# A change to a kernel

A Trainium2 kernel in raw Bass. Each change is traced through the code before it is run; then its result is given, and at the end why.

## The inputs

From the reference program:

~~~python
D_MODEL = 1024
BATCH = 1
SEQ = 256
DEPTH = 2
N_META = 16
BLOCK = 128
PAD = BLOCK - N_META
ROPE_THETA = 10000.0
NORM_EPS = 1e-6
MASK_VALUE = -1e30
MLA_HEADS = 8
MLA_Q_LORA = 256
MLA_KV_LORA = 128
MLA_NOPE = 64
MLA_ROPE = 32
MLA_V = 64
MLA_QK = MLA_NOPE + MLA_ROPE
SB_HEADS = 8
SB_HEAD_DIM = 64
DIFF_HEADS = 4
DIFF_HEAD_DIM = 64
DIFF_V_DIM = 2 * DIFF_HEAD_DIM
N_BRANCHES = 3
MLA_OUT = MLA_HEADS * MLA_V
SB_OUT = SB_HEADS * SB_HEAD_DIM
DIFF_QK = DIFF_HEADS * 2 * DIFF_HEAD_DIM
DIFF_OUT = DIFF_HEADS * DIFF_V_DIM
BRANCH_WIDTH = MLA_OUT + SB_OUT + DIFF_OUT
D_FF = 4 * D_MODEL
IN_SIZES = (MLA_Q_LORA, MLA_KV_LORA, MLA_ROPE,
            SB_OUT, SB_OUT, SB_OUT,
            DIFF_QK, DIFF_QK, DIFF_OUT,
            N_BRANCHES * D_MODEL)
IN_COLS = sum(IN_SIZES)
MOBA_HEAD_DIM = 128
MOBA_HEADS = D_MODEL // (2 * MOBA_HEAD_DIM)
MOBA_BLOCK = 256
MOBA_TOPK = 3
MOBA_QBLOCK = 32
GLA_DV = 128
GLA_HEADS = D_MODEL // (2 * GLA_DV)
GLA_DK = GLA_DV // 2
def setup_inputs(seed=0):
    out = dict(first_inputs(seed))
    for name, value in second_inputs(seed + 1).items():
        if name != "x":
            out[name + "_2"] = value
    return out
def setup_inputs(seed=0):
    import zlib
    import numpy as np
    out = dict(_drawn_inputs(seed))
    spreads = {}
    factors = {'mla_cq_norm_g': 8.0,
     'mla_ckv_norm_g': 6.136,
     'mla_q_norm_g': 8.0,
     'mla_k_norm_g': 7.693,
     'diff_q_norm_g': 3.447,
     'diff_k_norm_g': 3.57,
     'diff_out_norm_g': 3.11,
     'gate_b': 6.011,
     'rpe_bias_2': 10.772,
     'ev_gk_b_2': 8.0,
     'ev_norm_2': 27.923,
     'od_a_log_2': 3.989,
     'od_norm_2': 34.313}
    for name, (base, spread) in spreads.items():
        noise = np.random.default_rng([zlib.crc32(name.encode()), seed]).standard_normal(out[name].shape)
        drawn = base * np.exp(spread * noise) if base else spread * noise
        out[name] = __import__('jax').numpy.asarray(drawn.astype(out[name].dtype))
    for name, factor in factors.items():
        out[name] = (out[name] * factor).astype(out[name].dtype)
    return out
~~~

## The kernel

This version passes the check below. Parts that the changes do not touch are left out, as marked.

~~~python
import math
from contextlib import contextmanager
import numpy as np
import concourse.bass as bass
from concourse import mybir
F32 = mybir.dt.float32
ALU = mybir.AluOpType
ACT = mybir.ActivationFunctionType
AX = mybir.AxisListType.X
P = 128
D = 1024
DC = D // P
# ... lines 13 to 15 left out
DEPTH = 2
# ... lines 17 to 32 left out
CAP = 64
NOV = SEQ * TOPK // (CAP + 1) + 1
# ... lines 35 to 49 left out
def shape_constants():
# ... lines 51 to 88 left out
    c["before"] = i[:, None] < i[None]
# ... lines 90 to 94 left out
    at, out = 0, {}
# ... lines 96 to 99 left out
CONST_W = [("ident", P), ("ones", P), ("causal_add", SW), ("strict_neg", SW), ("strict_add", SW), ("scan_keep", SW),
           ("mla_cos", 48), ("mla_sin", 48), ("df_cos", 96), ("df_sin", 96), ("mb_add", 384), ("cum", P),
           ("chunk_ones", P), ("strictT", P), ("levelT", 6 * P), ("gla_causalT", CH), ("gla_keep", SEQ),
           ("bucket_rev", 512), ("before", P), ("iota", SEQ), ("token", 2), ("entry", NOV)]
# ... lines 104 to 111 left out
def dense_parts():
    def wide(name, index, c0, n, rows=D, step=256, r0=0):
        return [(name, index, r0, rows, c0 + s * step, step) for s in range(n)]
    parts = []
    for L in range(DEPTH):
# ... lines 117 to 128 left out
    shared = [wide(f"sh_w_{n}_2", L, 0, 1) if n != "down" else wide("sh_w_down_2", L, 0, 1, 256, D)
              for L in range(DEPTH) for n in ("gate", "up", "down")]
# ... lines 131 to 143 left out
        self.sem, self.n, self.known = nc.alloc_semaphore(name), 0, known.get(name, {})
        self.at, self.turns, self.loop = {}, {}, None
    def up(self, instruction, *what):
        instruction.then_inc(self.sem, 1)
        self.n += 1
        if what:
            self.at[what] = self.n
        return self.n
    def mark(self, *what):
        self.at[what] = self.n
# ... lines 154 to 158 left out
        what, i = self.loop
# ... lines 160 to 178 left out
def build(nc, io, out_ap, known):
    te, ve, ac, po, sp = nc.tensor, nc.vector, nc.scalar, nc.gpsimd, nc.sync
    sb = nc.alloc_sbuf_tensor
    PS = nc.alloc_psum_tensor("PS", [P, 8, 512], F32)
# ... lines 183 to 195 left out
    AR = sb("AR", [P, ARENA_N], F32)
# ... lines 197 to 233 left out
    def ps(*what):
        return PS[:, bank_of.get(what, 0), :]
    ident, ones = cst("ident"), cst("ones")
    ONE = EPSC[:, 2:3]
    S = SEQ
# ... lines 239 to 306 left out
    M_M8, M_RP, M_Y = ar.get(2, 8), ar.get(2, 72), ar.get(2, D)
# ... lines 308 to 311 left out
    M_HT, M_EX, M_XG, M_XT = ar.get(2, D), ar.get(2, 2, S), ar.get(DC, P), ar.get(D)
    M_PM, M_PWT, M_IW = ar.get(2, 2, CAP), ar.get(2, P), ar.get(NENT // 2 + 2, 3)
    M_IX = sb("IX", [P, 2], mybir.dt.uint32)
    M_NUM = ar.get(SEQ)
    tokens = [nc.dram_tensor(f"tokens{L}", (SEQ, D), F32, kind="Internal").ap() for L in range(DEPTH)]
    tokens_stored = [nc.alloc_semaphore(f"tokens_stored{L}") for L in range(DEPTH)]
    numbered = [nc.alloc_semaphore(f"numbered{L}") for L in range(DEPTH)]
    first_numbered = [nc.alloc_semaphore(f"first_numbered{L}") for L in range(DEPTH)]
    tokens_landed = [nc.alloc_semaphore(f"tokens_landed{L}") for L in range(DEPTH)]
    M_HB, M_YE, M_HM = ar.get(2, P), ar.get(2, 512), ar.get(256)
    M_MEM, M_ENT = ar.get(NOV, NE), ar.get(NOV)
    M_T1, M_FP, M_RP1, M_EID = ar.get(NOV, NE), ar.get(NE), ar.get(2, NE), ar.get(4 + NOV)
    B_GU, B_X, B_D = 4, 5, (6, 7)
# ... lines 325 to 329 left out
    def repeat(engine, done, n, *what):
        before = done.n
# ... lines 332 to 335 left out
        done.turns[what] = done.n - before
        if isinstance(n, int):
            done.n = before + n * done.turns[what]
    def tensor_program():
        PE, VE, AC = PES[0], VES[0], ACS[0]
# ... lines 341 to 344 left out
        def mm(out, lhsT, rhs, start=True, stop=True):
            return te.matmul(out, lhsT, rhs, start=start, stop=stop, skip_group_check=True)
# ... lines 347 to 349 left out
        def bank(what, *readers):
# ... lines 351 to 359 left out
            return PS[:, b, :]
# ... lines 361 to 374 left out
        def feature_steps(what, src, kc, width, n_slots, readers, fresh=None):
# ... lines 376 to 388 left out
        def token_steps(what, src, kc, tiles, n_slots, readers, step=256):
# ... lines 390 to 430 left out
        def first_layer(L):
# ... lines 432 to 568 left out
            with repeat(te, PE, 4, "ff1", L) as i:
                for s in range(4):
                    te.wait_ge(dense.ready[(n0 + s) % 4], 16 * ((n0 + s) // 4 + 1) + 16 * i)
                    slot = dense.slot(n0 + s, DC, 256)
                    for j in range(2):
                        b = 2 * s + j
                        te.wait_ge(VE.sem, VE.of("ff1 squared", L, b) - per + per * i)
                        if b == 2:
                            te.wait_ge(VE.sem, VE.of("ff1 ada", L) - per + per * i)
                            ada_sum(PS[:, b, T:T + 6], ("ff1 ada sums", L))
                        PE.up(sum_k(PS[:, b, lo:T], [slot[:, k, j * P:(j + 1) * P] for k in range(DC)],
# ... lines 580 to 588 left out
            with repeat(te, PE, 4, "ff2", L) as i:
                te.wait_ge(VE.sem, VE.of("ff2 added", L) - per + per * i)
                for s in range(4):
                    te.wait_ge(dense.ready[(n0 + s) % 4], 16 * ((n0 + s) // 4 + 1) + 16 * i)
                    slot = dense.slot(n0 + s, DC, 256)
                    for j in range(2):
                        for k in range(DC):
                            m = mm(PS[:, j, lo:T], slot[:, k, j * P:(j + 1) * P], F[:, 8 * s + k, lo:T],
                                   start=s == 0 and k == 0, stop=s == 3 and k == 7)
                    PE.up(m, "ff2 used", L, s)
                    if s == 0:
                        ada_sum(PS[:, 2, 0:6], ("ff2 ada sums", L))
# ... lines 601 to 799 left out
                        o = bank(("vn", t, r, q), VE)[r0:r0 + 64, :]
                        for h in range(4):
                            j = 4 * q + h
                            mm(o[:, h * P:(h + 1) * P], TT[:, j, r0:r0 + 64], VB[:, j, :], start=True, stop=False)
                            m = mm(o[:, h * P:(h + 1) * P], KCT[:, j, r0:r0 + 64], O_STATE[:, j, :], start=False, stop=True)
                        PE.up(m, "vn", t, r, q)
                    te.wait_ge(VE.sem, VE.of("vn", t, r, 1))
                    o = bank(("odd o", t, r), AC)
                    for j in range(8):
                        mm(o[:, j * CH:(j + 1) * CH], O_STATE[:, j, :], O_QC[:, j, t * P + r0:t * P + r0 + CH], start=True, stop=False)
                        m = mm(o[:, j * CH:(j + 1) * CH], VN[:, j, :], DT[:, j, r0:r0 + CH], start=False, stop=True)
                    PE.up(m, "odd o", t, r)
                    os = [bank(("kv", t, r, q), VE) for q in range(2)]
                    for j in range(8):
                        m = mm(os[j // 4][:, (j % 4) * P:(j % 4 + 1) * P], KEND[r0:r0 + 64, j, :], VN[r0:r0 + 64, j, :])
                    PE.up(m, "kv", t, r)
            run(norm_heads(("odd",), 2, [O_MIX[:, 0:4, :], O_MIX[:, 4:8, :]]))
            te.wait_ge(VE.sem, VE.of("odd mix"))
            layer_norm("odd ln", ("odd out",), feature_steps(("odd out",), O_MIX, DC, S, 4, lambda j: VE))
        def moe_layer(L):
            ring = experts[L]
            o = [bank(("router", L, t), AC) for t in range(2)]
            for k in range(DC):
                te.wait_ge(VE.sem, VE.of("moe h", L, k))
                for t in range(2):
                    m = mm(o[t][:, 0:NE], H[:, k, t * P:(t + 1) * P], RTR[:, L, k, :], start=k == 0, stop=k == DC - 1)
            PE.up(m, "router", L)
            held.extend((4, 5))
            for t in range(2):
                for q in range(2):
                    what = ("ht", L, t, q)
                    o = bank(what, AC)
                    for c in range(4):
                        m = transposed(o[:, c * P:(c + 1) * P], H[:, 4 * q + c, t * P:(t + 1) * P])
                    PE.up(m, *what)
            for bk in (4, 5):
                for done, label in owed[bk]:
                    te.wait_ge(done.sem, done.of(*label))
                owed[bk] = []
                slot = take(DC, 256)
                for f in range(2):
                    m = sum_k(PS[:, bk, f * S:(f + 1) * S], [slot[:, k, f * P:(f + 1) * P] for k in range(DC)],
                              [H[:, k, 0:S] for k in range(DC)])
                PE.up(m, "shared gate up", L, bk)
                used()
            te.wait_ge(VE.sem, VE.of("sel", L))
            o = bank(("ranks", L), VE)
            mm(o[:, 0:NE], cst("before"), M_SEL[:, 0, :])
            mm(o[:, NE:2 * NE], cst("before"), M_SEL[:, 1, :], stop=False)
            mm(o[:, NE:2 * NE], ones, M_SEL[:, 0, :], start=False)
            mm(o[:, 2 * NE:3 * NE], ones, M_SEL[:, 0, :], stop=False)
            PE.up(mm(o[:, 2 * NE:3 * NE], ones, M_SEL[:, 1, :], start=False), "ranks", L)
            held.clear()
            for b in range(8):
                for done, label in owed[b]:
                    te.wait_ge(done.sem, done.of(*label))
                owed[b] = []
            def numbers(p, *label):
                for t in range(2):
                    m = mm(PS[:, B_D[1], 0:3], M_PM[:, t], M_WA[:, t, bass.ds(p, 1), :], start=t == 0, stop=t == 1)
                PE.up(m, *label)
            te.wait_ge(VE.sem, VE.of("chosen 0", L))
            numbers(0, "numbers 0", L)
            te.wait_ge(VE.sem, VE.of("shared hidden", L))
            slot = take(2, D)
            for q in range(2):
                for t in range(2):
                    m = sum_k(PS[:, 2 * t + q, :], [M_EX[:, 1, k, t * P:(t + 1) * P] for k in range(2)],
                              [slot[:, k, 512 * q:512 * q + 512] for k in range(2)])
            PE.up(m, "shared down", L)
            used()
            def gather(half, what):
                for c in range(4):
                    m = transposed(PS[:, B_X, c * P:(c + 1) * P], M_XT[:, (4 * half + c) * P:(4 * half + c + 1) * P])
                PE.up(m, *what)
            def gate_up(slots, what):
                for g in range(2):
                    w = [slots(2 * g + e, DC, 256) for e in range(2)]
                    for k in range(DC):
                        for e in range(2):
# ... lines 880 to 893 stand in the diff
                PE.up(m, *what, q)
            def turn_hidden(what):
                for f in range(2):
                    m = transposed(PS[:, B_D[0], f * P:(f + 1) * P], M_HM[:, f * P:(f + 1) * P])
                PE.up(m, *what)
            def landed(first):
                def of(j, k, w):
                    te.wait_ge(*ring.landed(first + j))
                    return ring.slot(first + j, k, w)
                return of
            def landed_in(first, i):
                def of(j, k, w):
                    sem, count = ring.landed(first + j)
                    te.wait_ge(sem, count + 16 * i)
# ... lines 908 to 935 stand in the diff
            gather(0, ("first x0", L))
            te.wait_ge(AC.sem, AC.of("first x0", L))
            gather(1, ("first x1", L))
            static = lambda done, label: done.of(*label)
            pair(("pair", L, 0), 0, landed(0), 32, False, static)
            for p in range(1, STATIC):
                pair(("pair", L, p), p, landed(6 * p - 2), 16 * (p + 2), True, static)
            n0 = 6 * STATIC - 2
            with repeat(te, PE, NE // 2 - 1 - STATIC, "pairs", L) as i:
                pair(("pairs", L), i + STATIC, landed_in(n0, i), 16 * (STATIC + 2) + 16 * i, True,
                     lambda done, label: done.of(*label) + done.turns_of("pairs", L) * i)
            PE.mark("before more", L)
            turns = te.value_load(NTI[0:1, L:L + 1], min_val=1, max_val=1 + NOV // 2)
            with repeat(te, PE, turns, "more", L) as i:
                pair(("more", L), i + (NE // 2 - 1), landed_in(n0 + 6 * (NE // 2 - 1 - STATIC), i), 16 * (NE // 2 + 1) + 16 * i, True,
                     lambda done, label: done.of(*label) + done.turns_of("more", L) * i)
            te.wait_ge(VE.sem, VE.of("before more", L) + VE.turns_of("more", L) * turns)
            te.wait_ge(AC.sem, AC.of("before more", L) + AC.turns_of("more", L) * turns)
            return turns
        def moe_end(L, turns):
            ring = tails[L]
            def slots(j, k, w):
                te.wait_ge(ring[j], 16)
                return WM[:, 4 + j, 0:k * w].rearrange("p (k w) -> p k w", k=k)
            te.wait_ge(VE.sem, VE.of("last weights", L))
            w = [slots(e, 2, D) for e in range(2)]
            for q in range(2):
                for f in range(2):
                    for e in range(2):
                        m = mm(PS[e * CAP:(e + 1) * CAP, B_D[q], :], M_HB[:, f, e * CAP:(e + 1) * CAP],
                               w[e][:, f, 512 * q:512 * q + 512], start=f == 0, stop=f == 1)
                PE.up(m, "last down", L, q)
            te.wait_ge(tokens_landed[L], 16 * (NE // 2 + 1) + 16 * turns)
            for q in range(2):
                te.wait_ge(VE.sem, VE.of("last ye", L, q))
                for t in range(2):
                    m = mm(PS[:, 2 * t + q, :], M_PWT[:, t, :], M_YE[:, q, :], start=False, stop=False)
                PE.up(m, "summed", L, q)
            for b in range(8):
                owed[b] = []
            te.wait_ge(VE.sem, VE.of("y", L, 0))
            te.wait_ge(AC.sem, AC.of("y", L, 1))
            te.wait_ge(VE.sem, VE.of("y", L, 2))
            te.wait_ge(AC.sem, AC.of("y", L, 3))
            def y_turned():
                for c in range(DC):
                    o = bank(("yt", L, c), VE)
                    for t in range(2):
                        m = transposed(o[:, t * P:(t + 1) * P], M_Y[:, t, c * P:(c + 1) * P])
                    PE.up(m, "yt", L, c)
                    yield
            layer_norm(("ffn ln", L), ("yt", L), y_turned())
        te.wait_ge(first_loads, 64)
        te.wait_ge(VE.sem, VE.of("acc zeroed"))
        for L in range(DEPTH):
            first_layer(L)
        te.wait_ge(VE.sem, VE.of("ff2 ends", DEPTH - 1))
        ada_sum(PS[:, 0, 0:6], ("last ada sums",))
        te.wait_ge(VE.sem, VE.of("modulations"))
        te.wait_ge(later_loads, 64)
        even_mixer()
        turns = moe_layer(0)
        PE, VE, AC = PES[1], VES[1], ACS[1]
        moe_end(0, turns)
        odd_mixer()
        turns = moe_layer(1)
        PE, VE, AC = PES[2], VES[2], ACS[2]
        moe_end(1, turns)
    def vector_program():
        PE, VE, AC = PES[0], VES[0], ACS[0]
        def own():
            ve.wait_ge(VE.sem, VE.so_far())
        def copy(what, dst, src):
            ve.wait_ge(PE.sem, PE.of(*what))
            VE.up(ve.tensor_copy(dst, src), *what)
        def rms_apply(what, dst, src, n, width, gain):
            ve.wait_ge(AC.sem, AC.of(*what, "scale"))
            for j in range(n):
                VE.up(ve.scalar_tensor_tensor(dst[:, j, :], src[:, j, :], gain(j), ST[:, 0:width], ALU.mult, ALU.mult))
        def even_steps(what, n, dst):
# ... lines 1016 to 1025 left out
        def norm_rope(what, TMt, gain, d, nope, cos, sin, work, L):
# ... lines 1027 to 1037 left out
            x1, x2 = TMt[:, :, :, nope:nope + hf], TMt[:, :, :, nope + hf:d]
# ... lines 1039 to 1045 left out
            VE.up(ve.tensor_tensor(t4[0], x1, cb, ALU.mult))
            VE.up(ve.tensor_tensor(t4[1], x2, sbn, ALU.mult))
            VE.up(ve.tensor_tensor(t4[2], x1, sbn, ALU.mult))
            own()
            VE.up(ve.tensor_tensor(x1, t4[0], t4[1], ALU.subtract))
# ... lines 1051 to 1080 left out
        def first_layer(L):
# ... lines 1082 to 1228 left out
            with repeat(ve, VE, 4, "ff1", L) as i:
                for b in range(8):
# ... lines 1231 to 1233 left out
                    if b == 2:
                        ve.wait_ge(PE.sem, PE.of("ff1 ada sums", L) + PE.turns_of("ff1", L) * i)
                        VE.up(ada_out(PS[:, b, T:T + 6], bass.ds(i * 6 + 48 * L, 6)))
# ... lines 1237 to 1241 left out
            with repeat(ve, VE, 4, "ff2", L) as i:
                ve.wait_ge(PE.sem, PE.of("ff2 ada sums", L) + PE.turns_of("ff2", L) * i)
                VE.up(ada_out(PS[:, 2, 0:6], bass.ds(i * 6 + 48 * L + 24, 6)))
# ... lines 1245 to 1248 left out
                for j in range(2):
                    x = X[:, bass.ds(i * 2 + j, 1), lo:T]
                    VE.up(ve.tensor_tensor(x, x, PS[:, j:j + 1, lo:T], ALU.add), "ff2 added", L)
# ... lines 1252 to 1272 left out
        def layer_norm(what, finish):
            ve.wait_ge(PE.sem, PE.of(what, "sums"))
            own()
            for c in range(DC):
                VE.up(ve.scalar_tensor_tensor(X2[:, c, :], ps(what, "sums")[:, 0:S], -1.0 / D, X2[:, c, :], ALU.mult, ALU.add),
# ... lines 1278 to 1544 left out
        def moe_layer(L):
# ... lines 1546 to 1600 left out
            VE.up(ve.tensor_copy(M_CNT, ps("ranks", L)[:, 2 * NE:3 * NE]), "ranks", L)
            VE.up(ve.memset(M_ONES, 1.0))
            VE.up(ve.tensor_scalar(M_NUM, cst("iota"), -float(OUTSIDE), None, ALU.add))
            own()
            VE.up(ve.tensor_scalar(M_XE, M_CNT, float(CAP), None, ALU.is_gt))
            for q in (2, 3):
                VE.up(ve.tensor_scalar(M_FROM, M_CNT, float(q * CAP), None, ALU.is_gt))
                own()
                VE.up(ve.tensor_tensor(M_XE, M_XE, M_FROM, ALU.add))
                own()
            VE.up(ve.tensor_tensor_scan(M_FROM, M_ONES, M_XE, 0.0, ALU.mult, ALU.add))
            own()
            VE.up(ve.tensor_scalar(M_EVEN, cst("entry")[:, 0:NOV:2], M_FROM[:, NE - 1:NE], None, ALU.is_lt))
            own()
            VE.up(ve.tensor_reduce(M_NT[:, 0:1], M_EVEN, AX, ALU.add))
            own()
            VE.up(ve.tensor_scalar(M_NT[:, 1:2], M_NT[:, 0:1], 1.0, None, ALU.add))
            own()
            VE.up(ve.tensor_copy(NTI[:, L:L + 1], M_NT[:, 1:2]), "turns", L)
            def choose(p, *label):
                VE.up(ve.tensor_tensor(M_PM, cst("iota")[:, 0:CAP].unsqueeze(1).unsqueeze(1).broadcast_to([P, 2, 2, CAP]),
                                       M_RK[:, :, bass.ds(p * 2, 2)].unsqueeze(3).broadcast_to([P, 2, 2, CAP]), ALU.is_equal), *label)
            def numbers(p, column, made, *label):
                o = PS[:, B_D[1], 0:3]
                ve.tensor_scalar(M_IX[:, column:column + 1], o[:, 0:1], float(OUTSIDE), None, ALU.add).then_inc(made, 1)
                VE.up(ve.tensor_copy(M_IW[:, bass.ds(p, 1), :], o), *label)
            choose(0, "chosen 0", L)
            ex, hb = M_EX[:, 0], M_EX[:, 1]
            gp = PS[:, 4, :].rearrange("p (f s) -> p f s", f=2)
            up = PS[:, 5, :].rearrange("p (f s) -> p f s", f=2)
            ve.wait_ge(AC.sem, AC.of("shared sigmoid", L))
            VE.up(ve.tensor_tensor(ex, ex, gp, ALU.mult))
            own()
            ve.wait_ge(PE.sem, PE.of("shared gate up", L, 5))
            VE.up(ve.tensor_tensor(hb, ex, up, ALU.mult), "shared hidden", L)
            ve.wait_ge(PE.sem, PE.of("numbers 0", L))
            numbers(0, 0, first_numbered[L], "numbers 0", L)
            choose(1, "chosen 1", L)
            ve.wait_ge(PE.sem, PE.of("numbers 1", L))
            numbers(1, 1, first_numbered[L], "numbers 1", L)
            ent = cst("entry")
            grid = [P, NOV, NE]
            jb = ent.unsqueeze(2).broadcast_to(grid)
            def entries():
                VE.up(ve.tensor_tensor(M_FP, M_FROM, M_XE, ALU.subtract))
                VE.up(ve.tensor_scalar(M_RP1, rk, 1.0, None, ALU.add))
                VE.up(ve.tensor_tensor(M_MEM, jb, M_FROM.unsqueeze(1).broadcast_to(grid), ALU.is_lt))
                own()
                VE.up(ve.tensor_tensor(M_T1, jb, M_FP.unsqueeze(1).broadcast_to(grid), ALU.is_lt))
                own()
                VE.up(ve.tensor_tensor(M_MEM, M_MEM, M_T1, ALU.subtract))
                own()
                yield
                def of_entry(out, values):
                    VE.up(ve.tensor_tensor(M_T1, M_MEM, values.unsqueeze(1).broadcast_to(grid), ALU.mult))
                    own()
                    sums = M_T1 if len(out.shape) == 2 else M_T1.rearrange("p (a b) e -> p a b e", b=2)
                    VE.up(ve.tensor_reduce(out, sums, AX, ALU.add))
                    own()
                of_entry(M_ENT, M_FP)
                VE.up(ve.tensor_tensor(M_ENT, M_ENT, ent, ALU.subtract))
                own()
                VE.up(ve.tensor_scalar(M_ENT, M_ENT, -1.0, float(CAP), ALU.add, ALU.mult))
                yield
                for t in range(2):
                    more = M_RK[:, t, NE:NENT]
                    of_entry(more, M_RP1[:, t])
                    VE.up(ve.tensor_tensor(more, more, M_ENT, ALU.add))
                    own()
                    VE.up(ve.tensor_scalar(more, more, -1.0, None, ALU.add))
                    of_entry(M_WA[:, t, NE // 2:NENT // 2, 1:3], M_WT[:, t])
                    yield
                of_entry(M_EID[:, 4:4 + NOV], cst("iota")[:, 0:NE])
                for j in range(4):
                    VE.up(ve.memset(M_EID[:, j:j + 1], float(NE - 4 + j)))
                own()
                VE.up(ve.tensor_copy(EIDI[:, L, :], M_EID), "entries", L)
            def weights_turned(p):
                for q in range(2):
                    half = slice(CAP * q, CAP * q + CAP)
# ... lines 1681 to 1687 stand in the diff
                choose(p + 2, *what, "chosen")
                ve.wait_ge(AC.sem, at(AC, what + ("sigmoid",)))
# ... lines 1690 to 1701 stand in the diff
            for p in range(STATIC):
                pair(("pair", L, p), p, p > 0, static)
                own()
                advance(more_entries, 1)
            run(more_entries)
            own()
            with repeat(ve, VE, NE // 2 - 1 - STATIC, "pairs", L) as i:
                pair(("pairs", L), i + STATIC, True, lambda done, label: done.of(*label) + done.turns_of("pairs", L) * i)
            VE.mark("before more", L)
            turns = ve.value_load(NTI[0:1, L:L + 1], min_val=1, max_val=1 + NOV // 2)
            with repeat(ve, VE, turns, "more", L) as i:
                pair(("more", L), i + (NE // 2 - 1), True, lambda done, label: done.of(*label) + done.turns_of("more", L) * i)
            ve.wait_ge(PE.sem, PE.of("before more", L) + PE.turns_of("more", L) * turns)
            ve.wait_ge(AC.sem, AC.of("before more", L) + AC.turns_of("more", L) * turns)
            return lambda: weights_turned(turns + (NE // 2 - 2))
        def moe_end(L, last_weights):
            last_weights()
            VE.mark("last weights", L)
            for q in range(2):
                ve.wait_ge(PE.sem, PE.of("last down", L, q))
                VE.up(ve.tensor_copy(M_YE[:, q, :], PS[:, B_D[q], :]), "last ye", L, q)
            ve.wait_ge(PE.sem, PE.of("summed", L, 1))
            for t in range(2):
                VE.up(ve.tensor_copy(M_Y[:, t, 0:512], PS[:, 2 * t, :]), "y", L, 2 * t)
            for c in range(DC):
                ve.wait_ge(PE.sem, PE.of("yt", L, c))
                VE.up(ve.scalar_tensor_tensor(X2[:, c, :], ps("yt", L, c)[:, 0:S], MOD[:, L, 40 + c:41 + c], X2[:, c, :], ALU.mult, ALU.add),
                      "yt", L, c)
            if L < DEPTH - 1:
                layer_norm(("ffn ln", L), modulated(1, "odd h"))
                scaled_and_shifted("ffn", L)
            else:
                layer_norm(("ffn ln", L), lambda c: VE.up(
                    ve.tensor_scalar(X2[:, c, :], X2[:, c, :], col("ln_ffn_g_2", 8 * L + c), col("ln_ffn_b_2", 8 * L + c), ALU.mult, ALU.add),
                    "finished", c))
        ve.wait_ge(first_loads, 64)
        VE.up(ve.memset(EPSC[:, 0:1], EPS))
        VE.up(ve.memset(EPSC[:, 1:2], LN_EPS))
        VE.up(ve.memset(EPSC[:, 2:3], 1.0))
        VE.up(ve.memset(EPSC[:, 3:4], 0.0), "eps")
        ve.wait_ge(AC.sem, AC.of("c sigmoid"))
        c_in = COLS[:, COL_AT["c_2"][0]:COL_AT["c_2"][0] + DC]
        VE.up(ve.tensor_tensor(CA[:], CA[:], c_in, ALU.mult))
        VE.up(ve.memset(ACC, 0.0), "acc zeroed")
        own()
        for L in range(DEPTH):
            first_layer(L)
        ve.wait_ge(PE.sem, PE.of("last ada sums"))
        VE.up(ada_out(PS[:, 0, 0:6], slice(96, 102)))
        own()
        for L in range(DEPTH):
            for q in (1, 4):
                VE.up(ve.tensor_scalar(MOD[:, L, 8 * q:8 * q + 8], MOD[:, L, 8 * q:8 * q + 8], 1.0, None, ALU.add))
        ve.wait_ge(later_loads, 64)
        x_moved = AR[:, 0:DC * S].rearrange("p (a b) -> p a b", a=DC)
        VE.up(ve.tensor_copy(x_moved, X[:, :, META:T]))
        own()
        VE.up(ve.tensor_copy(X2, x_moved), "modulations")
        own()
        even_mixer()
        last_weights = moe_layer(0)
        PE, VE, AC = PES[1], VES[1], ACS[1]
        moe_end(0, last_weights)
        odd_mixer()
        last_weights = moe_layer(1)
        PE, VE, AC = PES[2], VES[2], ACS[2]
        moe_end(1, last_weights)
    def scalar_program():
        PE, VE, AC = PES[0], VES[0], ACS[0]
        Copy, Exp, Ln, Square, Abs, Sigmoid = ACT.Copy, ACT.Exp, ACT.Ln, ACT.Square, ACT.Abs, ACT.Sigmoid
        def own():
            if AC.n:
                ac.wait_ge(AC.sem, AC.so_far())
        def act(dst, src, f, bias=0.0, scale=1.0):
            return ac.activation(dst, src, f, bias=bias, scale=scale)
        def copy(what, dst, src):
            ac.wait_ge(PE.sem, PE.of(*what))
            AC.up(act(dst, src, Copy), *what)
        def inverse_root(what, sums, width, n):
            ac.wait_ge(PE.sem, PE.of(*sums))
# ... lines 1782 to 1799 left out
        def norm_rope(what, TMt, d, work, L, between=iter(())):
# ... lines 1801 to 1822 left out
        def first_layer(L):
# ... lines 1824 to 1827 left out
            inverse_root(("x", L), ("x square sums", L), T, D)
# ... lines 1829 to 1928 left out
            inverse_root(("x2", L), ("x2 square sums", L), T - lo, D)
            per = VE.turns_of("ff1", L)
            with repeat(ac, AC, 4, "ff1", L) as i:
                for b in range(8):
                    ac.wait_ge(PE.sem, PE.of("ff1", L, b) + PE.turns_of("ff1", L) * i)
                    ac.wait_ge(VE.sem, VE.of("ff1 squared", L, b) - per + per * i)
                    AC.up(act(RL[:, b:b + 1, lo:T], PS[:, b:b + 1, lo:T], ACT.Relu), "ff1 relu", L, b)
        def layer_norm(what):
# ... lines 1937 to 1940 left out
            AC.up(act(ST[:, 0:S], ps(what, "square sums")[:, 0:S], Ln, EPSC[:, 1:2], 1.0 / D), what, "square sums")
# ... lines 1942 to 2070 left out
        def moe_layer(L):
# ... lines 2072 to 2079 left out
            AC.up(act(M_EX[:, 0], PS[:, 4, :].rearrange("p (f s) -> p f s", f=2), Sigmoid), "shared sigmoid", L)
            def x_half(half, label, count):
                ac.wait_ge(PE.sem, count)
                AC.up(act(M_XG[:, 4 * half:4 * half + 4, :], PS[:, B_X, :].rearrange("p (c s) -> p c s", c=4), Copy), *label)
            x_half(0, ("first x0", L), PE.of("first x0", L))
            x_half(1, ("first x1", L), PE.of("first x1", L))
            def pair(what, at):
                AC.at[what + ("x1 read before",)] = AC.n - (0 if what == ("pair", L, 0) else 1)
                AC.at[what + ("turned before",)] = AC.n
                ac.wait_ge(PE.sem, at(PE, what + ("gu", 1)))
                AC.up(act(M_HM, PS[:, B_GU, 0:256], Sigmoid), *what, "sigmoid")
                x_half(0, what + ("x0",), at(PE, what + ("x0",)))
                x_half(1, what + ("x1",), at(PE, what + ("x1",)))
                ac.wait_ge(PE.sem, at(PE, what + ("hb",)))
                AC.up(act(M_HB, PS[:, B_D[0], 0:2 * P].rearrange("p (f s) -> p f s", f=2), Copy), *what, "hb")
# ... lines 2095 to 2099 left out
            AC.mark("before more", L)
# ... lines 2101 to 2104 left out
            ac.wait_ge(PE.sem, PE.of("before more", L) + PE.turns_of("more", L) * turns)
            ac.wait_ge(VE.sem, VE.of("before more", L) + VE.turns_of("more", L) * turns)
        def moe_end(L):
            ac.wait_ge(PE.sem, PE.of("summed", L, 1))
            for t in range(2):
                AC.up(act(M_Y[:, t, 512:1024], PS[:, 2 * t + 1, :], Copy), "y", L, 2 * t + 1)
# ... lines 2111 to 2126 left out
        for L in range(DEPTH):
# ... lines 2128 to 2131 left out
        PE, VE, AC = PES[1], VES[1], ACS[1]
# ... lines 2133 to 2135 left out
        PE, VE, AC = PES[2], VES[2], ACS[2]
        moe_end(1)
    def gpsimd_program():
        PE, VE, AC = PES[0], VES[0], ACS[0]
        for L in range(DEPTH):
# ... lines 2141 to 2156 left out
        def moe_layer(L):
# ... lines 2158 to 2164 left out
            def fetch(column):
                po.indirect_dma_start(M_XT, None, tokens[L],
                                      bass.IndirectOffsetOnAxis(M_IX[:, column:column + 1], 0), bounds_check=SEQ - 1,
                                      oob_is_err=False).then_inc(tokens_landed[L], 16)
            def numbers_made():
                po.wait_ge(numbered[L], 1)
                po.sem_clear(numbered[L])
# ... lines 2172 to 2174 left out
            po.wait_ge(PE.sem, PE.of("first x1", L))
# ... lines 2176 to 2184 left out
        for L in range(DEPTH):
# ... lines 2186 to 2273 left out
        for L in range(DEPTH):
# ... lines 2275 to 2297 left out
def kernel(**inputs):
# ... lines 2299 to 2310 left out
    arrays["experts"] = np.stack([[[slot_of(get[f"moe_w_{n}_2"][L, e]) for n in ("gate", "up", "down")] for e in range(NE)]
# ... lines 2312 to 2324 left out
    return np.ascontiguousarray(y.transpose(2, 1, 0).reshape(1, SEQ, D))
~~~

## The check

Each version is built for the chip and then run in the instruction-level simulator with its race detector on. The run must end, and the outputs must be finite and agree with the reference within bounds. A version can fail by a data race, a semaphore race, a deadlock, NaN or inf, wrong values, a read of memory that it has not written, or a refusal by the build. The simulator fills memory that was never written with NaN and refuses most reads of bytes that still belong to an earlier tile. The race detector takes semaphore waits and drains, with what follows from them, as order. Queue order serves between TensorE's matmuls and transposes, except in the row-tile case below; on another engine it does not order a compute instruction's write after an earlier compute instruction's read, whatever the distance. It also counts as data races, when nothing orders them, two engines on one PSUM bank and 32-partition quadrant, reads included; two matmuls from different row tiles of one tiling mode into one bank and quadrant; and two Pool instructions in which different Q7 cores both read or both write the same 16 partitions, the cores being counted from each operand's start partition. A wait on an engine's compute instruction covers its earlier compute instructions. Most reads of SBUF or PSUM bytes last written under another tensor's name are refused, padding included.

## Change 1, to the kernel above

~~~diff
--- before.py
+++ after.py
@@ -880,14 +880,12 @@
                             m = mm(PS[e * CAP:(e + 1) * CAP, B_GU, g * 256:(g + 1) * 256], M_XG[:, k, e * CAP:(e + 1) * CAP],
                                    w[e][:, k, :], start=k == 0, stop=k == DC - 1)
                     PE.up(m, *what, g)
-            def down(slots, what):
-                w = [slots(e, 2, D) for e in range(2)]
-                for q in range(2):
-                    for f in range(2):
-                        for e in range(2):
-                            m = mm(PS[e * CAP:(e + 1) * CAP, B_D[q], :], M_HB[:, f, e * CAP:(e + 1) * CAP],
-                                   w[e][:, f, 512 * q:512 * q + 512], start=f == 0, stop=f == 1)
-                    PE.up(m, *what, q)
+            def down(q, w, what):
+                for f in range(2):
+                    for e in range(2):
+                        m = mm(PS[e * CAP:(e + 1) * CAP, B_D[q], :], M_HB[:, f, e * CAP:(e + 1) * CAP],
+                               w[e][:, f, 512 * q:512 * q + 512], start=f == 0, stop=f == 1)
+                PE.up(m, *what, q)
             def add_up(q, what):
                 for t in range(2):
                     m = mm(PS[:, 2 * t + q, :], M_PWT[:, t, :], M_YE[:, q, :], start=False, stop=False)
@@ -908,28 +906,29 @@
                     return ring.slot(first + j, k, w)
                 return of
             def pair(what, p, slots, landings, before, at):
-                PE.at[what + ("added before",)] = PE.n - 1
+                PE.at[what + ("added before",)] = PE.n
                 te.wait_ge(AC.sem, at(AC, what + ("x1 read before",)))
                 gate_up(lambda j, k, w: slots(j, k, w), what + ("gu",))
+                te.wait_ge(tokens_landed[L], landings)
+                gather(0, what + ("x0",))
+                te.wait_ge(VE.sem, at(VE, what + ("chosen",)))
+                numbers(p + 2, *what, "numbers")
+                w = [slots(4 + e, 2, D) for e in range(2)] if before else None
                 if before:
                     te.wait_ge(AC.sem, at(AC, what + ("turned before",)))
-                    te.wait_ge(VE.sem, at(VE, what + ("numbers before",)))
-                    down(lambda j, k, w: slots(4 + j, k, w), what + ("d",))
-                te.wait_ge(tokens_landed[L], landings)
-                gather(0, what + ("x0",))
+                    down(0, w, what + ("d",))
+                te.wait_ge(AC.sem, at(AC, what + ("x0",)))
+                gather(1, what + ("x1",))
                 if before:
+                    te.wait_ge(VE.sem, at(VE, what + ("numbers",)))
+                    down(1, w, what + ("d",))
                     te.wait_ge(VE.sem, at(VE, what + ("ye", 0)))
                     add_up(0, what + ("added",))
-                te.wait_ge(AC.sem, at(AC, what + ("x0",)))
-                gather(1, what + ("x1",))
-                te.wait_ge(VE.sem, at(VE, what + ("chosen",)))
+                te.wait_ge(VE.sem, at(VE, what + ("hidden",)))
+                turn_hidden(what + ("hb",))
                 if before:
                     te.wait_ge(VE.sem, at(VE, what + ("ye", 1)))
-                numbers(p + 2, *what, "numbers")
-                if before:
                     add_up(1, what + ("added",))
-                te.wait_ge(VE.sem, at(VE, what + ("hidden",)))
-                turn_hidden(what + ("hb",))
             te.wait_ge(VE.sem, VE.of("chosen 1", L))
             numbers(1, "numbers 1", L)
             te.wait_ge(tokens_landed[L], 16)
@@ -1681,7 +1680,6 @@
                     VE.up(ve.tensor_scalar(M_PWT[half].rearrange("p t s -> p (t s)"), M_NUM[half], M_IW[half, bass.ds(p, 1), 0],
                                            M_IW[half, bass.ds(p, 1), 1 + q], ALU.is_equal, ALU.mult))
             def pair(what, p, before, at):
-                VE.at[what + ("numbers before",)] = VE.n
                 if before:
                     ve.wait_ge(PE.sem, at(PE, what + ("added before",)))
                     weights_turned(p - 1)
@@ -1690,12 +1688,12 @@
                 VE.up(ve.tensor_tensor(M_HM, M_HM, PS[:, B_GU, 0:256], ALU.mult))
                 own()
                 VE.up(ve.tensor_tensor(M_HM, M_HM, PS[:, B_GU, 256:512], ALU.mult), *what, "hidden")
+                ve.wait_ge(PE.sem, at(PE, what + ("numbers",)))
+                numbers(p + 2, 0, numbered[L], *what, "numbers")
                 if before:
                     for q in range(2):
                         ve.wait_ge(PE.sem, at(PE, what + ("d", q)))
                         VE.up(ve.tensor_copy(M_YE[:, q, :], PS[:, B_D[q], :]), *what, "ye", q)
-                ve.wait_ge(PE.sem, at(PE, what + ("numbers",)))
-                numbers(p + 2, 0, numbered[L], *what, "numbers")
             static = lambda done, label: done.of(*label)
             own()
             more_entries = entries()
~~~

### Trace

1. The diff by hunk.
 - `down` now takes one `q` and a ready `w`. It touches `B_D[q]` (banks 6 and 7), `M_HB` and ring slots 4 and 5 of the pair.
 - TensorE `pair`: `"added before"` goes from `PE.n - 1` to `PE.n`. New order: gate_up (bank 4), `tokens_landed` wait, gather 0 (bank 5), numbers (bank 7), down 0 (6), gather 1 (5), down 1 (7), add_up 0 (banks 0, 2), turn_hidden (6), add_up 1 (banks 1, 3). The wait on `"numbers before"` is gone; one on `"numbers"` is new.
 - VectorE `pair`: the `"numbers before"` mark is gone.
 - VectorE `pair`: `numbers(p + 2, ...)` moves ahead of the two `ye` copies.

2. Counts. A pair with `before` still gives TensorE ten increments: gu 2, x0, numbers, d 2, x1, added 2, hb. Pair 0 gives six. Turn lengths therefore stay as they were. In the old order the last two were added 1 and hb, hence `PE.n - 1`; now added 1 is last, so `PE.n` names it. For pair 1, `PE.n` is hb of pair 0, which is later than needed but already reachable: hb of pair 0 needs only VectorE's hidden of pair 0. In a loop the mark is the count before the first trip, and `turns_of * i` moves it to the end of trip i-1.

3. `M_PWT` and `M_YE`. VectorE starts pair p with `ve.wait_ge(PE.sem, at(PE, what + ("added before",)))`, which covers added 0 and added 1 of pair p-1. `weights_turned(p - 1)` and both later `ye` copies may then overwrite what those matmuls read. On the read side, add_up 0 waits on ye 0 and add_up 1 on ye 1, and `weights_turned` stands before either in VectorE's program, so each wait covers it.

4. Bank 7, the main suspect because its two uses inside one pair have changed order. Can numbers of pair p overwrite d 1 of pair p-1 before VectorE has copied it? add_up 1 of pair p-1 waited on `("ye", 1)`, earlier in TensorE's stream. In pair 1 the previous content is numbers of pair 0; the `("chosen",)` wait of pair 1 covers VectorE's earlier numbers read. In pair 0 the `("chosen",)` wait covers the read of numbers 1 likewise.
 Can down 1 overwrite numbers of the same pair? `te.wait_ge(VE.sem, at(VE, what + ("numbers",)))` stands just before it. That label is set by the `tensor_copy` to `M_IW`, and the `M_IX` `tensor_scalar`, the other reader of the bank, precedes it on VectorE, so both are covered. The removed `"numbers before"` wait guarded the previous pair's numbers against down, and is replaced by this. ye 1 waits on d 1. The PSUM rule of the Trainium skill, that any two engines on one bank and quadrant collide even when both only read, is kept for bank 7: between numbers and down 1 TensorE touches only banks 6 and 5.

5. Bank 6. Its writers are down 0 and turn_hidden; its readers are ye 0 (VectorE) and the hb copy (ScalarE). down 0 waits on `("turned before",)`, the count after the previous pair's hb copy, the last ScalarE instruction of a pair. The previous ye 0 was waited for before add_up 0 of that pair. turn_hidden of this pair comes after the wait on ye 0, so the d 0 copy is finished. In pair 0 turn_hidden keeps the waits it had. ScalarE's hb copy waits on PE hb, which lies after that. ye 0 on bank 6 may overlap down 1 on bank 7: different banks.

6. `M_HB`. down 0 and down 1 read it in pair p; ScalarE rewrites it after PE hb of pair p. Both downs precede turn_hidden in TensorE's queue, and matmuls complete in program order, so the hb count covers them.

7. Banks 4 and 5, `M_XG`, `M_HM`. gate_up of pair p+1 overwrites bank 4, read by sigmoid and by VectorE's hidden. The `("hidden",)` wait of pair p is still in TensorE's stream before it, and hidden itself follows sigmoid. gather 0 overwrites bank 5 after `("x1 read before",)` at the pair's start; gather 1 waits on ScalarE's x0. The x0 copy overwrites half of `M_XG` after PE x0, which follows gate_up. `M_HM` is rewritten by the next sigmoid, after ScalarE's hb wait has covered turn_hidden.

8. `numbered`, `M_IX` and the fetch. VectorE now increments `numbered` earlier. Could it do so before GpSimd has cleared it for the previous pair, or write `M_IX` while the DMA still reads its indices? Pair p waits `16 * (p + 2)`: pair 0 needs 32 (both first fetches), pair 1 needs 48 (the fetch pair 0 caused), a loop trip adds 16 per i. TensorE's numbers follows that wait in the new order too, and VectorE's numbers waits on TensorE's. So the previous fetch has landed before `M_IX` changes. GpSimd's pair order is among the left-out lines; `numbers_made` shows wait then clear, and it must precede the fetch that uses the number. The chain from fetch to TensorE to VectorE is unbroken.

9. `M_PM`, `M_IW`, `M_WA`. `choose` of pair p+1 overwrites `M_PM` after VectorE's wait on PE numbers of pair p. `weights_turned(p - 1)` reads a row of `M_IW` written in pair p-3 (or by numbers 0 and 1), with TensorE waits on VectorE and back in between. Columns of `M_WA` written by `entries()` lie at `NE // 2` and up and come before the chosen mark of any pair that uses them in VectorE's order.

10. Ring slots. `w` is fetched once and used by both downs; its waits on landings come before both. Gate and up slots are asked for first, so ring order holds. Which count frees a slot is left out. The `("d", 1)` label remains and still follows the last use of both slots.

11. Deadlock, pair p with `before`. TensorE: gu needs ScalarE's earlier x1; x0 needs an earlier fetch; numbers needs chosen, which needs added of pair p-1. d 0 needs hb of pair p-1. x1 needs ScalarE x0, after sigmoid, after gu 1. d 1 needs VectorE numbers, which needs hidden (sigmoid) and PE numbers: both upstream. ye 0 needs d 0; VectorE reaches it after numbers. hb needs hidden. added 1 needs ye 1, which needs d 1. No edge points forward. GpSimd's fetch in pair p can gate only pair p+1.

12. Ends of the loops. After `"more"`, TensorE waits for all VectorE and ScalarE turns, so `last down` on banks 6 and 7 follows the last numbers, ye and hb copies. VectorE waits for all TensorE turns before the last `weights_turned`, so added 1 standing last is covered.

13. Weighing. Operands, shapes and start flags are unchanged; only order and waits differ. The riskiest new access is down 1 into bank 7 over this pair's numbers, closed by the `at(VE, what + ("numbers",))` wait. The early VectorE numbers is closed by the landing wait that precedes TensorE's numbers. The residual doubt is in unseen GpSimd and queue lines. The forecast is that the version will pass.

Verdict before the run: it passes the check (chance of passing: 90 in 100).

### Result

The version failed with a data race.

~~~text
RaceCondition: Single-core race (core 0)
WRITE(AR) without proper synchronization with prior op READ(AR) which is PE instruction #3680, but this WRITE is only synchronized with PE instructions through #3679. The current op is SDMA packets on SWDGE queue 0 (qPoolDynamic) engines 0,1,2,3,4,5,6,7,8,9,10,11,12,13,14,15 (#13 on engine 0).
Prior Instruction I-3866 :  PE Matmult wait:S[ac_done0]>=515 out=[dt.float32@PS_set+2560:[[4096, 128], [1, 128]]] in=[dt.float32@CST_set:[[5050, 128], [1, 128]], dt.float32@AR_set+8242:[[19608, 128], [1, 128]]] start_tensor_calc=True stop_tensor_calc=True is_transpose=True tile_size=(128, 128) tile_position=(0, 0) 
Current Instruction I-12203 :  PL DMACopy out=[dt.float32@AR_set+7730:[[19608, 128], [1, 1024]]] in=[dt.float32@tokens0_set:[[1024, 256], [1, 1024]], dt.uint32@IX_set:[[2, 128], [1, 1]], R[Pool_val_255_12201]] queue=qPoolDynamic mode=Copy oob_is_err=False cce_op=AluOpType.bypass single_packet=False ant_dge_precooked=False  update:S[tokens_landed0]+=16
~~~

## Trying a fix

The fetch writes 1024 columns at AR+7730 over a transpose's read at AR+8242, that is 7730+512, output at PS+2560, bank 5. So AR+7730 is M_XT and the reader is the first transpose of gather 1, PE #3680; the DMA is ordered only through #3679. The fetch likely follows `numbered`, which VectorE raises after waiting on PE numbers. Change 1 put `numbers(p + 2, *what, "numbers")` before `gather(1, what + ("x1",))`; formerly it stood after. Step 8 guarded M_IX and the clear, not M_XT. In pair 0, without down 0, numbers directly precedes gather 1, which fits the adjacent counts. A repair must put gather 1 before the `numbered` increment. Moving TensorE's numbers behind gather 1 does this for all pairs without another wait; GpSimd's pair lines are left out.

~~~diff
--- before.py
+++ after.py
@@ -912,6 +912,4 @@
                 te.wait_ge(tokens_landed[L], landings)
                 gather(0, what + ("x0",))
-                te.wait_ge(VE.sem, at(VE, what + ("chosen",)))
-                numbers(p + 2, *what, "numbers")
                 w = [slots(4 + e, 2, D) for e in range(2)] if before else None
                 if before:
@@ -920,4 +918,6 @@
                 te.wait_ge(AC.sem, at(AC, what + ("x0",)))
                 gather(1, what + ("x1",))
+                te.wait_ge(VE.sem, at(VE, what + ("chosen",)))
+                numbers(p + 2, *what, "numbers")
                 if before:
                     te.wait_ge(VE.sem, at(VE, what + ("numbers",)))
~~~

PE numbers now counts after both gathers, so VectorE's wait, the `numbered` increment and the fetch follow every read of M_XT. Increments per pair stay six and ten. down 1 still waits for VectorE's numbers, and down 0 uses only bank 6, guarded by ScalarE's hb copy. gather 1 needs only x0, so no cycle forms. The remaining risk is a left-out GpSimd or weight-queue wait that another moved instruction breaks; that seems small. Chance of passing: 89 in 100.

The patched version passed the check.

The run confirms the order that the patch restores; on a chip the patched version was not run. It bears out the guess, marked likely, that the left-out fetch lines follow `numbered`. The patch cures the fault. It gives up TensorE's numbers ahead of down 0 and gather 1, but keeps it ahead of down 1, and VectorE's numbers ahead of the `ye` copies. A VectorE wait on x1 before its numbers is another place, untested. The try's "must" was too strong: the fetch has to follow gather 1, but the `numbered` increment need not, since a GpSimd wait on PE's x1 before the fetch would also give that order; this too is untested.

## Why change 1 failed

A wait on an engine's compute instruction covers that instruction and its earlier compute ones, with what follows from the waits before them, but not its later ones. Before the change, gather 1 was among the earlier ones of numbers.

On a chip the harm is possible, not certain (not run). The Trainium skill's architecture page calls unsynchronised concurrent access a real hazard, and no printed line holds the DMA back. If it won inside pair p, half 1 would hold the rows of pair p+2 instead of pair p+1.

The trace in hindsight. Step 8 fell short. It asked whether the earlier `numbered` could hurt `M_IX` or the semaphore, and closed with "The chain from fetch to TensorE to VectorE is unbroken". That chain orders the previous fetch before numbers; the one that mattered is the last read of the destination before the next fetch. `M_XT` is named in no step. Step 1 lists only bank 5 for the gathers, and step 7 covers bank 5 and `M_XG` but not the gathers' source.

Step 11's "GpSimd's fetch in pair p can gate only pair p+1" treats the fetch as something waited for, never as a writer inside pair p. Step 13 therefore credits the landing wait with closing the early numbers, which it does not.

The printed `fetch` with destination `M_XT`, `numbers_made`, and `gather` reading `M_XT` pointed to it, though GpSimd's order inside a pair is left out; so did `po.wait_ge(PE.sem, PE.of("first x1", L))`, a guard on a second half-read. The bank 7 analysis in step 4 holds.

To carry over. When a step whose completion releases a DMA is moved earlier, list every read that still needs the old contents of the DMA's destination buffer and check that each is still ordered before the DMA, by the release or by another wait, besides checking the DMA's index buffer and semaphore.
